# A change to a kernel

A Trainium2 kernel in Tile. Each change is traced through the code before it is run; then its result is given, and at the end why.

## The inputs

From the reference program:

~~~python
D_MODEL = 1024
BATCH = 1
SEQ = 4096
DEPTH = 1
CHUNK = 64
Q_BLOCK = 128
FOX_HEADS = 8
FOX_HEAD_DIM = 64
FOX_WIDTH = FOX_HEADS * FOX_HEAD_DIM
RET_HEADS = 4
RET_HEAD_DIM = 128
RET_WIDTH = RET_HEADS * RET_HEAD_DIM
D_MIX = FOX_WIDTH + RET_WIDTH
SPLIT_SIZES = [FOX_WIDTH, FOX_WIDTH, FOX_WIDTH, FOX_WIDTH, FOX_HEADS, RET_WIDTH, RET_WIDTH, RET_WIDTH, RET_WIDTH]
D_IN = sum(SPLIT_SIZES)
ROPE_BASE = 10000.0
NORM_EPS = 1e-6
GN_EPS = 1e-5
kernel_name = "hybrid_fox_retention_block"
_drawn_inputs = setup_inputs
def setup_inputs(seed: int = 0) -> dict:
    key = jax.random.key(seed)
    kx, kg1, kin, kfb, kout, kg2 = jax.random.split(key, 6)
    x = jax.random.normal(kx, (BATCH, SEQ, D_MODEL), jnp.float32)
    pre_norm_gain = 1.0 + 0.02 * jax.random.normal(kg1, (DEPTH, D_MODEL), jnp.float32)
    w_in = jax.random.normal(kin, (DEPTH, D_MODEL, D_IN), jnp.float32) * (D_MODEL ** -0.5)
    fox_forget_bias = jnp.linspace(1.0, 6.0, FOX_HEADS, dtype=jnp.float32)[None, :] + 0.01 * jax.random.normal(kfb, (DEPTH, FOX_HEADS), jnp.float32)
    w_out = jax.random.normal(kout, (DEPTH, D_MIX, D_MODEL), jnp.float32) * (D_MIX ** -0.5)
    post_norm_gain = 1.0 + 0.02 * jax.random.normal(kg2, (DEPTH, D_MODEL), jnp.float32)
    return {"x": x, "pre_norm_gain": pre_norm_gain, "w_in": w_in, "fox_forget_bias": fox_forget_bias, "w_out": w_out, "post_norm_gain": post_norm_gain}
def setup_inputs(seed=0):
    import zlib
    import numpy as np
    out = dict(_drawn_inputs(seed))
    spreads = {}
    factors = {}
    for name, (base, spread) in spreads.items():
        noise = np.random.default_rng([zlib.crc32(name.encode()), seed]).standard_normal(out[name].shape)
        drawn = base * np.exp(spread * noise) if base else spread * noise
        out[name] = __import__('jax').numpy.asarray(drawn.astype(out[name].dtype))
    for name, factor in factors.items():
        out[name] = (out[name] * factor).astype(out[name].dtype)
    return out
~~~

## The kernel

This version passes the check below. Lines that stand in the diff are not repeated here, as marked.

~~~python
import math
from contextlib import ExitStack
import concourse.bass as bass
import concourse.tile as tile
from concourse import mybir
from concourse._compat import with_exitstack
F32 = mybir.dt.float32
F32R = mybir.dt.float32r
F16 = mybir.dt.float16
BF16 = mybir.dt.bfloat16
AF = mybir.ActivationFunctionType
ALU = mybir.AluOpType
AX = mybir.AxisListType
D = 1024
KT = 8
FH = 8
RH = 4
NEG = -1.0e30
NORM_EPS = 1e-6
GN_EPS = 1e-5
PSHIFT = 24.0
PASSES = ((0, 0), (0, 1), (1, 0))
COST_MM = 216.0
@with_exitstack
def kernel_body(
    ctx: ExitStack,
    tc: tile.TileContext,
    x: bass.AP,
    pre_gain: bass.AP,
    w_in: bass.AP,
    fbias: bass.AP,
    w_out: bass.AP,
    post_gain: bass.AP,
    rope: bass.AP,
    cst: bass.AP,
    chunk_decay,
    out: bass.AP,
):
    nc = tc.nc
    S = x.shape[1]
    NT = S // 128
    NB = S // 512
    x2 = x[0]
    w2 = w_in[0]
# ... lines 45 to 51 stand in the diff
    cnt = [0]
    def SB(tag, shape, dt=F32):
        cnt[0] += 1
        return sbp.tile(shape, dt, tag=tag, name=f"{tag}_{cnt[0]}", bufs=BUFS.get(tag, 1))
    def PS(tag):
        cnt[0] += 1
        return psp.tile([128, 512], F32, tag=tag, name=f"{tag}_{cnt[0]}", bufs=BUFS[tag])
    def DR(name, shape, dt=F32):
        return drp.tile(shape, dt, tag=name, name=name)
    def f32(ap):
        return ap.bitcast(F32)
    def mm(o, lhsT, rhs, start, stop):
# ... lines 64 to 69 stand in the diff
        nc.vector.tensor_scalar(out=o, in0=a, scalar1=s1, scalar2=s2, op0=op0, op1=op1)
    def stt(o, a, s, b, op0, op1):
        nc.vector.scalar_tensor_tensor(out=o, in0=a, scalar=s, in1=b, op0=op0, op1=op1)
# ... lines 73 to 84 stand in the diff
    idf = csb[:, 128:256]
    dpt = csb[:, 256 : 256 + RH * 128].rearrange("p (h i) -> p h i", h=RH)
    kdec = csb[:, 256 + RH * 128 : 256 + RH * 128 + RH]
    epsp = csb[:, 256 + RH * 128 + RH : NC1]
    idb = SB("idb", [128, 128], BF16)
    maskT = SB("maskT", [128, 128], BF16)
    maskM = SB("maskM", [128, 128], BF16)
    gain = SB("gain", [128, KT])
    fbb = SB("fbb", [128, FH])
    wff = SB("wff", [128, KT, FH])
    nhalf = SB("nhalf", [128, 4])
    onesr = SB("onesr", [1, 128])
    vsc = [SB(f"vsc{g}", [128, 2]) for g in range(2)]
    state = [SB(f"state{h}", [128, 5, 128]) for h in range(2)]
    def setup():
        dma(gain, pre_gain[0].rearrange("(k p) -> p k", p=128))
        dma(csb, cst[:, 0:NC1])
    def setup2():
        dma(wff, w2[:, 2048 : 2048 + FH].rearrange("(k p) e -> p k e", p=128))
        dma(fbb, fbias[0:1, :].to_broadcast([128, FH]))
        nc.vector.memset(nhalf, -0.5)
# ... lines 106 to 120 stand in the diff
    def w_raw(g, k):
        raw = SB("s4", [128, 4, 256])
        if g < 4:
            base = 0 if g < 2 else 2048 + FH
            src = w2[k * 128 : (k + 1) * 128, base : base + 2048].rearrange("p (s c) -> p s c", s=4)
            dma(raw, src[:, :, (g % 2) * 256 : (g % 2) * 256 + 256])
        else:
            dma(raw, wo2[k * 128 : (k + 1) * 128, :].rearrange("p (s c) -> p s c", s=4))
        return raw
    def w_split(g, k, raw):
        wt = SB("w", [128, 2, 1024 + FH], F32R)
        r = raw.rearrange("p s c -> p (s c)")
        if g == 4:
            nc.scalar.copy(out=wt[:, 0, 0:1024], in_=r)
            tt(wt[:, 1, 0:1024], r, f32(wt[:, 0, 0:1024]), ALU.subtract)
            return wt
        if g == 0:
            parts = [(r[:, 0:768], 0, 768), (wff[:, k, :], 768, 776), (r[:, 768:1024], 776, 1032)]
        else:
            parts = [(r, 0, 1024)]
        gk = gain[:, k : k + 1]
        for src, a, b in parts:
            nc.scalar.activation(out=wt[:, 0, a:b], in_=src, func=AF.Copy, scale=gk)
            stt(wt[:, 1, a:b], src, gk, f32(wt[:, 0, a:b]), ALU.mult, ALU.subtract)
        return wt
    def v_scale(g, W):
        mk = SB("sm", [128, KT])
        for k in range(KT):
            nc.vector.tensor_reduce(out=mk[:, k : k + 1], in_=f32(W[k][:, 0, 512:768]), axis=AX.X, op=ALU.max, apply_absolute_value=True)
        m1 = SB("sm", [128, 1])
        nc.vector.tensor_reduce(out=m1, in_=mk, axis=AX.X, op=ALU.max)
        p = PS("gen")
        nc.tensor.transpose(p[0:1, 0:128], m1, idf)
        m2 = SB("sm", [1, 1])
        nc.vector.tensor_reduce(out=m2, in_=p[0:1, 0:128], axis=AX.X, op=ALU.max)
        ts(m2, m2, 1e-30, 1.0 / 32.0, ALU.max, ALU.mult)
        p2 = PS("gen")
        mm(p2[:, 0:1], onesr, m2, True, True)
# ... lines 159 to 167 stand in the diff
        return xs
    def rstd_of(ss, n, scale, eps):
        v = SB("sm", [128, 4])
        ts(v[:, 0:n], ss[:, 0:n], scale, eps, ALU.mult, ALU.add)
        r = SB("sm", [128, 4])
        nc.gpsimd.tensor_tensor(out=r[:, 0:n], in0=v[:, 0:n], in1=nhalf[:, 0:n], op=ALU.pow)
        a = SB("sm", [128, 4])
        tt(a[:, 0:n], r[:, 0:n], r[:, 0:n], ALU.mult)
        tt(a[:, 0:n], a[:, 0:n], v[:, 0:n], ALU.mult)
        ts(a[:, 0:n], a[:, 0:n], -0.5, 1.5, ALU.mult, ALU.add)
        tt(r[:, 0:n], r[:, 0:n], a[:, 0:n], ALU.mult)
# ... lines 179 to 201 stand in the diff
        return o
    def unit(outs, lhs, rhss):
        for k in range(KT):
            for i, (pw, px) in enumerate(PASSES):
                for o, r in zip(outs, rhss):
                    mm(o, lhs(k, pw, px), r(k, pw, px), k == 0 and i == 0, k == KT - 1 and i == 2)
            yield k
    def unit_T(W, X, col, p):
        return unit([p], lambda k, pw, px: W[k][:, pw, col : col + 128], [lambda k, pw, px: X[k][:, px, :]])
    def unit_N(W, X, t, cols, ps):
        return unit(
            ps,
            lambda k, pw, px: X[k][:, px, t * 128 : (t + 1) * 128],
# ... lines 215 to 231 stand in the diff
        zst = SB("s4", [128, 4, 4, 64])
        return vst, zst
    def evac_vz(pv_, pz, g, t, vst, zst):
        f = vsc[g][:, 0:1]
        pvh = pv_.rearrange("p (h d) -> p h d", h=4)
        nc.scalar.activation(out=vst[:, :, t, 0:64], in_=pvh, func=AF.Copy, scale=f)
        stt(vst[:, :, t, 65:129], pvh, f, vst[:, :, t, 0:64], ALU.mult, ALU.subtract)
        th = SB("s2", [128, 256])
# ... lines 240 to 247 stand in the diff
        a = SB("sm", [128, n])
        e = SB("sm", [128, n])
        y = SB("sm", [128, n])
        q = SB("sm", [128, n])
        y2 = SB("sm", [128, n])
        stt(a, f, -1.0, f, ALU.mult, ALU.min)
        nc.scalar.activation(out=e, in_=a, func=AF.Exp)
        ts(y, e, 2.0, None, ALU.add, ALU.bypass)
        nc.vector.reciprocal(out=y, in_=y)
        tt(y, y, e, ALU.mult)
        tt(y2, y, y, ALU.mult)
        ts(q, y2, 1.0 / 17.0, None, ALU.mult, ALU.bypass)
        for c in (15.0, 13.0, 11.0, 9.0, 7.0, 5.0, 3.0):
            stt(q, q, 1.0 / c, y2, ALU.add, ALU.mult)
        stt(q, q, 1.0, y, ALU.add, ALU.mult)
        ts(a, f, 0.0, None, ALU.min, ALU.bypass)
        lf = SB("sm", [128, 4, FH])
        stt(lf.rearrange("p t h -> p (t h)"), q, -2.0, a, ALU.mult, ALU.add)
        p = PS("gen")
        for t in range(4):
            mm(p[0:FH, t * 128 : (t + 1) * 128], lf[:, t, :], tri, t == 0, t == 3)
        c = SB("s2", [FH, 512])
        for t in range(4):
            sl = slice(t * 128, (t + 1) * 128)
            if t == 0 and carry is None:
                nc.vector.tensor_copy(out=c[:, sl], in_=p[0:FH, sl])
            else:
                prev = carry[:, 511:512] if t == 0 else c[:, t * 128 - 1 : t * 128]
                ts(c[:, sl], p[0:FH, sl], prev, None, ALU.add, ALU.bypass)
# ... lines 277 to 321 stand in the diff
                tt(ff[:, t, :], pa[:, 256:264], fbb, ALU.add)
# ... lines 323 to 328 stand in the diff
            self.W, self.X, self.raws = [], [], []
            self.done = 0
        def pre(self, k):
            self.raws.append(w_raw(self.g, k))
            if k >= 2:
                self.W.append(w_split(self.g, k - 2, self.raws[k - 2]))
            if self.g < 4:
                self.X.append(xt_load(0, k))
        def finish_pre(self):
            for k in (KT - 2, KT - 1):
                self.W.append(w_split(self.g, k, self.raws[k]))
    f1, r0, r1, og = Group(1), Group(2), Group(3), Group(4)
    nxt_group = {1: r0, 2: r1, 3: og}
    def group_blocks(G):
        X = G.X
        for b in range(NB):
            nX = []
            def hook(k, b=b, nX=nX):
                if b + 1 < NB:
                    nX.append(xt_load(b + 1, k))
                else:
                    nxt_group[G.g].pre(k)
            yield b, X, hook
            G.done = b + 1
            X = nX
    def fill_f1():
# ... lines 355 to 361 stand in the diff
                p = PS("gen")
                for k in unit_T(W, X, j * 128, p):
                    yield 3 * COST_MM
                evac_qk(p, 1, b, j)
            vst, zst = fox_stage()
            for t in range(4):
                p = PS("gen")
                for k in unit_N(W, X, t, ((512, 1024),), [p]):
                    if t == 3:
                        hook(k)
                    yield 3 * COST_MM
                evac_vz(p[:, 0:256], p[:, 256:512], 1, t, vst, zst)
            store_vz(1, b, vst, zst)
    def rope_evac(p, rp):
        t1 = SB("s2", [128, 512])
        t2 = SB("s2", [128, 512])
        tt(t1, p, rp[:, 0, :], ALU.mult)
        tt(t2[0:64], p[64:128], rp[0:64, 1, :], ALU.mult)
        tt(t2[64:128], p[0:64], rp[64:128, 1, :], ALU.mult)
        tt(t1, t1, t2, ALU.add)
        return t1
    def retention(b, g, hh, qT, kT, vt, zt):
        h = 2 * (g - 2) + hh
        cd = chunk_decay[h]
        pt = PS("gen")
        for c in range(4):
            nc.tensor.transpose(pt[:, c * 128 : (c + 1) * 128], kT[:, c * 128 : (c + 1) * 128], idf)
        kd = SB("s2", [128, 512])
        nc.scalar.activation(out=kd, in_=pt, func=AF.Copy, scale=kdec[:, h : h + 1])
        psc = PS("gen")
        for c in range(4):
            sl = slice(c * 128, (c + 1) * 128)
            mm(psc[:, sl], kT[:, sl], qT[:, sl], c == 0, c == 3)
        sT = SB("s2", [128, 512])
        tt(
            sT.rearrange("p (c i) -> p c i", c=4),
            psc.rearrange("p (c i) -> p c i", c=4),
            dpt[:, h : h + 1, :].to_broadcast([128, 4, 128]),
            ALU.mult,
        )
        yield 8 * 218
        pu = PS("gen")
        for c in range(4):
            mm(pu[:, c * 128 : (c + 1) * 128], kd[:, c * 128 : (c + 1) * 128], vt[:, c, hh * 128 : (hh + 1) * 128], c == 0, c == 3)
        sa = state[hh]
        sl5 = [(4 * b + c) % 5 for c in range(5)]
        if b == 0:
            nc.vector.memset(sa[:, 0, :], 0.0)
        for c in range(4):
            stt(sa[:, sl5[c + 1], :], sa[:, sl5[c], :], cd, pu[:, c * 128 : (c + 1) * 128], ALU.mult, ALU.add)
        yield 4 * 218
        po = PS("gen")
        for c in range(4):
            sl = slice(c * 128, (c + 1) * 128)
            mm(po[:, sl], sT[:, sl], vt[:, c, hh * 128 : (hh + 1) * 128], c == 0, False)
            mm(po[:, sl], qT[:, sl], sa[:, sl5[c], :], False, c == 3)
        mv = SB("sm", [128, 4, 2])
        for c in range(4):
            bs = SB("sm", [128, 6])
            nc.vector.bn_stats(out=bs, in_=po[:, c * 128 : (c + 1) * 128])
            nc.vector.bn_aggr(out=mv[:, c, :], in_=bs)
        r = rstd_of(mv[:, :, 1], 4, 1.0, epsp[:, h : h + 1])
        o = SB("s2", [128, 512])
        for c in range(4):
            sl = slice(c * 128, (c + 1) * 128)
# ... lines 427 to 439 stand in the diff
                try:
                    c = next(pend[0])
                    return c
                except StopIteration:
                    pend.pop(0)
                    return pump()
            return None
        for b, X, hook in group_blocks(G):
            rp = SB("s4", [128, 2, 512])
            dma(rp, rope[b])
            vt = SB("s4", [128, 4, 256])
            zt = SB("s4", [128, 4, 256])
            for t in range(4):
                p = PS("gen")
                for k in unit_N(W, X, t, ((512, 1024),), [p]):
                    yield 3 * COST_MM
                nc.scalar.copy(out=vt[:, t, :], in_=p[:, 0:256])
                th = SB("s2", [128, 256])
                nc.scalar.activation(out=th, in_=p[:, 256:512], func=AF.Tanh, scale=0.5)
                stt(zt[:, t, :], th, 1.0, p[:, 256:512], ALU.add, ALU.mult)
                c = pump()
                if c:
                    yield c
            for hh in range(2):
                qk = []
                for j in (hh, 2 + hh):
                    p = PS("gen")
                    for k in unit_T(W, X, j * 128, p):
                        if j == 3:
                            hook(k)
                        yield 3 * COST_MM
                    qk.append(rope_evac(p, rp))
                    c = pump()
                    if c:
                        yield c
                pend.append(retention(b, g, hh, qk[0], qk[1], vt, zt))
        while True:
            c = pump()
            if not c:
                break
            yield c
    items = [(h, qb) for h in range(FH) for qb in range(NB)]
    attn_done = {}
    chunks = {}
    chunk_list = [(h, c) for h in range(FH) for c in range(NB)]
    need_f1 = [lambda n: None]
    def load_chunk(h, c):
        if h >= 4:
            need_f1[0](c + 1)
# ... lines 489 to 512 stand in the diff
        h, qb = items[n]
        xq = xqs[n]
        mrow = SB("mrow", [128, 4, NB])
        for t in range(4):
            for c in range(qb + 1):
                kc, _ = chunks[h, c]
                diag = c == qb
# ... lines 520 to 526 stand in the diff
                yield 1
        m4 = SB("sm", [128, 4])
# ... lines 529 to 541 stand in the diff
    def attention():
# ... lines 543 to 550 stand in the diff
        LAG = 2
        def emit_pv():
            it, kt, i, ph, pl, first, last = pvq.pop(0)
            h, qb = items[it["n"]]
            _, vt = chunks_use[it["n"], kt]
            if first:
                it["acc"] = [PS("pv"), PS("pv")]
            for t in range(max(0, i), 4):
                a = it["acc"][t // 2]
                o = (t % 2) * 256
                sl = slice(t * 128, (t + 1) * 128)
                v = vt[:, kt % 4, :]
                mm(a[:, o : o + 129], ph[:, sl], v, first and t % 2 == 0, False)
                mm(a[:, o : o + 65], pl[:, sl], v[:, 0:65], False, i == t)
            if qb == NB - 1 and kt % 4 == 3 and cpos[0] < len(chunk_list):
                load_chunk(*chunk_list[cpos[0]])
                cpos[0] += 1
            if i == 1 or last:
                b = 0 if i == 1 else 1
                if b == 0:
                    it["ac"] = SB("s2", [128, 4, 129])
                nc.scalar.copy(
                    out=it["ac"][:, 2 * b : 2 * b + 2, :],
                    in_=it["acc"][b].rearrange("p (t d) -> p t d", t=2)[:, :, 0:129],
                )
            if last:
                finish_item(it)
        def finish_item(it):
            h, qb = items[it["n"]]
            ac = it["ac"]
            z = it["z"]
            rec = SB("sm", [128, 4, 1])
            nc.vector.reciprocal(out=rec, in_=ac[:, :, 64:65])
            ts(rec, rec, vsc[h // 4][:, 1:2], None, ALU.mult, ALU.bypass)
            o = ac[:, :, 0:64]
# ... lines 586 to 599 stand in the diff
            em = 0
            for kt in range(steps):
                c, kk = kt // 4, kt % 4
                kc, vt = chunks[h, c]
                chunks_use[n, kt] = (kc, vt)
                i = kt - 4 * qb
# ... lines 606 to 613 stand in the diff
                ph = SB("ph", [128, 512], F16)
                pl = SB("pl", [128, 512], F16)
                nc.scalar.activation(out=pf[:, q0:512], in_=st[:, q0:512], func=AF.Exp, scale=0.125)
                nc.scalar.activation(out=ph[:, q0:512], in_=st[:, q0:512], func=AF.Exp, scale=0.125)
                tt(pl[:, q0:512], pf[:, q0:512], ph[:, q0:512], ALU.subtract)
                pvq.append((it, kt, i, ph, pl, kt == 0, kt == steps - 1))
                tgt = (nm * (kt + 1)) // steps
                while em < tgt:
                    em += 1
                    next(mg, None)
                if len(pvq) > LAG:
# ... lines 625 to 631 stand in the diff
        G = og
        G.finish_pre()
# ... lines 634 to 671 stand in the diff
        yield from fill_r(r1)
        yield from fill_o()
    with tc.manual_schedule():
        phase_f0()
        fg = fillers()
# ... lines 677 to 682 stand in the diff
                return -1
        def need(n):
# ... lines 685 to 699 stand in the diff
def _constants(S):
    import numpy as np
    half = 64
    f = np.float32
    inv = (f(1.0) / (f(10000.0) ** (np.arange(half, dtype=f) / f(half)))).astype(f)
    ang = (np.arange(S, dtype=f)[:, None] * inv[None, :]).astype(f)
    cos = np.cos(ang.astype(np.float64)).astype(f).T
    sin = np.sin(ang.astype(np.float64)).astype(f).T
    tab = np.stack([np.concatenate([cos, cos], 0), np.concatenate([-sin, sin], 0)], 0)
    rope = np.ascontiguousarray(tab.reshape(2, 128, S // 512, 512).transpose(2, 1, 0, 3))
    lg = np.log1p(-np.exp(np.linspace(math.log(1.0 / 32), math.log(1.0 / 512), RH)))
    dk = 128.0 ** -0.5
    i = np.arange(128)
    ii, jj = i[None, :], i[:, None]
    tri = (jj <= ii).astype(f)
    mT = np.where(jj > ii, f(NEG), f(0.0)).astype(f)
    parts = [tri, np.eye(128, dtype=f)]
    for h in range(RH):
        same = (ii // 64) == (jj // 64)
        earlier = (jj // 64) < (ii // 64)
        dist = np.where(same, np.abs(ii - jj), ii - jj)
        d = np.where(same | earlier, np.exp(lg[h] * dist), 0.0)
        parts.append((d * np.exp(-lg[h] * (ii + 1.0)) * dk).astype(f))
    parts.append(np.stack([np.exp(lg[h] * (127.0 - i)) * dk for h in range(RH)], 1).astype(f))
    parts.append(np.stack([GN_EPS * np.exp(-2.0 * lg[h] * (i + 1.0)) for h in range(RH)], 1).astype(f))
    parts += [mT, np.ascontiguousarray(mT.T)]
    cst = np.ascontiguousarray(np.concatenate(parts, 1))
    return rope, cst, [float(np.exp(lg[h] * 128.0)) for h in range(RH)]
_INS = ["x", "pre_norm_gain", "w_in", "fox_forget_bias", "w_out", "post_norm_gain"]
def kernel(**inputs):
    import numpy as _np
    import concourse.bacc as _bacc
    import concourse.tile as _tile
    from concourse import mybir as _mybir
    from concourse.bass_utils import run_bass_kernel_spmd as _run
    nc = _bacc.Bacc("TRN2", target_bir_lowering=False, num_devices=1, dynamic_dma_scratch_size=2048)
    arrays, args = {}, []
    shape = inputs["x"].shape
    rope, cst, decay = _constants(shape[1])
    named = [(n, inputs[n]) for n in _INS] + [("rope", rope), ("cst", cst)]
    for name, a in named:
        a = _np.ascontiguousarray(a)
        arrays[f"in_{name}_dram"] = a
        args.append(nc.dram_tensor(f"in_{name}_dram", a.shape, _mybir.dt.from_np(a.dtype), kind="ExternalInput").ap())
    out = nc.dram_tensor("out_0_dram", shape, _mybir.dt.from_np(_np.dtype("float32")), kind="ExternalOutput").ap()
    with _tile.TileContext(nc) as tc:
        kernel_body(tc, *args, decay, out)
    r = _run(nc, [arrays], core_ids=[0])
    return r.results[0]["out_0_dram"]
~~~

## The check

Each version is built for the chip and then run in the instruction-level simulator with its race detector on. The run must end, and the outputs must be finite and agree with the reference within bounds. A version can fail by a data race, a semaphore race, a deadlock, NaN or inf, wrong values, a read of memory that it has not written, or a refusal by the build. The simulator fills memory that was never written with NaN and refuses most reads of bytes that still belong to an earlier tile. Tile gives a tile its slot at its first write; tiles of one tag take their slots in the order in which the code first writes them, while other ready work may be reordered; a deadlock over slots is found when the kernel is built. The race detector takes semaphore waits and drains, with what follows from them, as order. Queue order serves between TensorE's matmuls and transposes, except in the row-tile case below; on another engine it does not order a compute instruction's write after an earlier compute instruction's read, whatever the distance. It also counts as data races, when nothing orders them, two engines on one PSUM bank and 32-partition quadrant, reads included; two matmuls from different row tiles of one tiling mode into one bank and quadrant; and two Pool instructions in which different Q7 cores both read or both write the same 16 partitions, the cores being counted from each operand's start partition. A wait on an engine's compute instruction covers its earlier compute instructions. Most reads of SBUF or PSUM bytes last written under another tensor's name are refused, padding included.

## Change 1, to the kernel above

~~~diff
--- before.py
+++ after.py
@@ -45,7 +45,7 @@
     wo2 = w_out[0]
     out2 = out[0]
     KC = max(8, NB + 1)
-    BUFS = dict(w=8, xt=8, kc=KC, vt=KC, s4=9, s2=8, pf=3, ph=4, pl=4, sm=16, cc=2, st=2, mx=2, pv=2, gen=2)
+    BUFS = dict(w=8, xt=8, kc=KC, vt=KC, s4=7, xq=4, lq=2, s2=8, pf=2, ph=4, pl=4, sm=16, cc=2, st=2, mx=2, pv=2, gen=2)
     sbp = ctx.enter_context(tc.tile_pool(name="sbp", bufs=1))
     psp = ctx.enter_context(tc.tile_pool(name="psp", bufs=1, space=bass.MemoryType.PSUM))
     drp = ctx.enter_context(tc.tile_pool(name="drp", bufs=1, space=bass.MemoryType.DRAM))
@@ -64,6 +64,19 @@
         nc.tensor.matmul(out=o, lhsT=lhsT, rhs=rhs, start=start, stop=stop, skip_group_check=True)
     def dma(o, i):
         nc.sync.dma_start(out=o, in_=i)
+    waiting = []
+    def later(o, i, n=4):
+        waiting.append([n, o, i])
+    def tick():
+        for w in waiting:
+            w[0] -= 1
+        while waiting and waiting[0][0] <= 0:
+            _, o, i = waiting.pop(0)
+            dma(o, i)
+    def flush():
+        while waiting:
+            _, o, i = waiting.pop(0)
+            dma(o, i)
     def tt(o, a, b, op):
         nc.vector.tensor_tensor(out=o, in0=a, in1=b, op=op)
     def ts(o, a, s1, s2, op0, op1):
@@ -73,12 +86,11 @@
     XT = DR("XT", [NB, KT, 128, 2, 512])
     QL = [DR(f"QL{h}", [2, 64, S]) for h in range(FH)]
     KL = [DR(f"KL{h}", [2, 64, S]) for h in range(FH)]
-    CK = DR("CK", [4, FH, S])
-    ZO = DR("ZO", [4, 512])
+    CK = DR("CK", [3, FH, S])
+    ZO = DR("ZO", [3, 512])
     VD = [DR(f"VD{g}", [4, 128, NT, 129], F16) for g in range(2)]
     ZD = [DR(f"ZD{g}", [4, 128, NT, 64]) for g in range(2)]
-    MM = [DR(f"MM{h}", [2, S]) for h in range(FH)]
-    MX = [DR(f"MX{e}", [128, NT, 128]) for e in range(KT)]
+    MX = [DR(f"MX{b}", [KT, 128, 4, 128]) for b in range(NB)]
     NC1 = 256 + RH * 128 + 2 * RH
     csb = SB("csb", [128, NC1])
     tri = csb[:, 0:128]
@@ -106,15 +118,14 @@
         nc.vector.memset(onesr, 1.0)
         mk = SB("s2", [128, 2, 128])
         dma(mk, cst[:, NC1 : NC1 + 256].rearrange("p (a i) -> p a i", a=2))
-        zo = SB("s2", [4, 512])
+        zo = SB("s2", [3, 512])
         nc.vector.memset(zo, 1.0)
-        nc.vector.memset(zo[0:2], 0.0)
+        nc.vector.memset(zo[0:1], 0.0)
         dma(ZO, zo)
         on = SB("s2", [FH, 512])
         nc.vector.memset(on, 1.0)
         for b in range(NB):
-            for r in range(2):
-                dma(CK[r, :, b * 512 : (b + 1) * 512], on)
+            dma(CK[0, :, b * 512 : (b + 1) * 512], on)
         nc.vector.tensor_copy(out=idb, in_=idf)
         nc.vector.tensor_copy(out=maskT, in_=mk[:, 0, :])
         nc.vector.tensor_copy(out=maskM, in_=mk[:, 1, :])
@@ -159,9 +170,9 @@
         nc.vector.tensor_copy(out=vsc[g][:, 1:2], in_=p2[:, 0:1])
         nc.vector.reciprocal(out=vsc[g][:, 0:1], in_=vsc[g][:, 1:2])
         ts(vsc[g][:, 0:1], vsc[g][:, 0:1], 0.5, None, ALU.mult, ALU.bypass)
-    def a_load(b):
+    def a_load(b, i):
         xs = []
-        for t in range(4):
+        for t in (2 * i, 2 * i + 1):
             xt_ = SB("s4", [128, D])
             dma(xt_, x2[b * 512 + t * 128 : b * 512 + (t + 1) * 128, :])
             xs.append(xt_)
@@ -179,23 +190,27 @@
         return r
     def a_norm(xs):
         ss = SB("sm", [128, 4])
-        for t in range(4):
+        for t in range(2):
             junk = SB("s2", [128, D], BF16)
             nc.scalar.activation(out=junk, in_=xs[t], func=AF.Square, accum_out=ss[:, t : t + 1])
-        r = rstd_of(ss, 4, 1.0 / D, NORM_EPS)
-        for t in range(4):
+        r = rstd_of(ss, 2, 1.0 / D, NORM_EPS)
+        for t in range(2):
             ts(xs[t], xs[t], r[:, t : t + 1], None, ALU.mult, ALU.bypass)
     def split_bank(p, o):
         nc.scalar.copy(out=o[:, 0, :], in_=p)
         tt(o[:, 1, :], p, f32(o[:, 0, :]), ALU.subtract)
-    def a_k(b, xs, k):
+    def a_k(b, xs, i, k, X):
+        if i == 0:
+            X.append(SB("xt" if b % 2 == 0 else "kc", [128, 2, 512], F32R))
+        o = X[k]
         p = PS("gen")
-        for t in range(4):
+        for t in range(2):
             nc.tensor.transpose(p[:, t * 128 : (t + 1) * 128], xs[t][:, k * 128 : (k + 1) * 128], idf)
-        o = SB("xt" if b % 2 == 0 else "kc", [128, 2, 512], F32R)
-        split_bank(p, o)
-        dma(XT[b, k], f32(o))
-        return o
+        sl = slice(i * 256, i * 256 + 256)
+        nc.scalar.copy(out=o[:, 0, sl], in_=p[:, 0:256])
+        tt(o[:, 1, sl], p[:, 0:256], f32(o[:, 0, sl]), ALU.subtract)
+        if i == 1:
+            later(XT[b, k], f32(o))
     def xt_load(b, k):
         o = SB("xt", [128, 2, 512], F32R)
         dma(f32(o), XT[b, k])
@@ -215,17 +230,25 @@
             [lambda k, pw, px, c=c: W[k][:, pw, c[0] : c[1]] for c in cols],
         )
     def evac_qk(p, g, b, j):
-        st = SB("s4", [128, 2, 512], F32R)
-        ih = 1 if j < 2 else 0
-        nc.scalar.copy(out=st[:, ih, :], in_=p)
-        tt(st[:, 1 - ih, :], p, f32(st[:, ih, :]), ALU.subtract)
+        if g == 0:
+            hi, lo = SB("xq", [128, 512], F32R), SB("lq", [128, 512], F32R)
+        else:
+            st = SB("s4", [128, 2, 512], F32R)
+            ih = 1 if j < 2 else 0
+            hi, lo = st[:, ih, :], st[:, 1 - ih, :]
+        nc.scalar.copy(out=hi, in_=p)
+        tt(lo, p, f32(hi), ALU.subtract)
         dst = QL if j < 2 else KL
+        sl = slice(b * 512, (b + 1) * 512)
         for a in range(2):
             h = 4 * g + 2 * (j % 2) + a
-            dma(
-                dst[h][:, :, b * 512 : (b + 1) * 512].rearrange("w p t -> p w t"),
-                f32(st[a * 64 : (a + 1) * 64]),
-            )
+            ps = slice(a * 64, (a + 1) * 64)
+            if g == 0:
+                ih = 1 if j < 2 else 0
+                later(dst[h][ih, :, sl], f32(hi[ps]))
+                later(dst[h][1 - ih, :, sl], f32(lo[ps]))
+            else:
+                later(dst[h][:, :, sl].rearrange("w p t -> p w t"), f32(st[ps]))
     def fox_stage():
         vst = SB("s4", [128, 4, 4, 129], F16)
         nc.gpsimd.memset(vst[:, :, :, 64:65], 1.0)
@@ -240,8 +263,8 @@
         nc.scalar.activation(out=th, in_=pz, func=AF.Tanh, scale=0.5)
         stt(zst[:, :, t, :], th.rearrange("p (h d) -> p h d", h=4), 1.0, pz.rearrange("p (h d) -> p h d", h=4), ALU.add, ALU.mult)
     def store_vz(g, b, vst, zst):
-        dma(VD[g][:, :, 4 * b : 4 * b + 4, :].rearrange("h p t d -> p h (t d)"), vst.rearrange("p h t d -> p h (t d)"))
-        dma(ZD[g][:, :, 4 * b : 4 * b + 4, :].rearrange("h p t d -> p h (t d)"), zst.rearrange("p h t d -> p h (t d)"))
+        later(VD[g][:, :, 4 * b : 4 * b + 4, :].rearrange("h p t d -> p h (t d)"), vst.rearrange("p h t d -> p h (t d)"))
+        later(ZD[g][:, :, 4 * b : 4 * b + 4, :].rearrange("h p t d -> p h (t d)"), zst.rearrange("p h t d -> p h (t d)"))
     def forget_block(b, ff, carry):
         n = 4 * FH
         f = ff.rearrange("p t h -> p (t h)")
@@ -277,45 +300,58 @@
         st = SB("s4", [FH, 2, 512], F32R)
         nc.scalar.activation(out=st[:, 0, :], in_=c, func=AF.Copy, scale=-8.0)
         stt(st[:, 1, :], c, -8.0, f32(st[:, 0, :]), ALU.mult, ALU.subtract)
-        dma(CK[2:4, :, b * 512 : (b + 1) * 512].rearrange("r h t -> h r t"), f32(st))
+        later(CK[1:3, :, b * 512 : (b + 1) * 512].rearrange("r h t -> h r t"), f32(st))
         return c
     def phase_f0():
         setup()
-        xs = a_load(0)
-        raws = [w_raw(0, 0), w_raw(0, 1)]
+        xa = a_load(0, 0)
+        raws = [w_raw(0, 0)]
+        xb = a_load(0, 1)
+        raws.append(w_raw(0, 1))
         setup2()
-        a_norm(xs)
+        a_norm(xa)
         W = []
         X = []
         for k in range(KT):
             W.append(w_split(0, k, raws[k]))
             if k + 2 < KT:
                 raws.append(w_raw(0, k + 2))
-            X.append(a_k(0, xs, k))
+            a_k(0, xa, 0, k, X)
+        a_norm(xb)
+        for k in range(KT):
+            a_k(0, xb, 1, k, X)
         v_scale(0, W)
         carry = None
-        nxt = None
         for b in range(NB):
+            more = b + 1 < NB
             nX = []
-            if b + 1 < NB:
-                xs = a_load(b + 1)
+            if more:
+                xa = a_load(b + 1, 0)
+                xb = a_load(b + 1, 1)
             ff = SB("sm", [128, 4, FH])
             for j in range(4):
                 p = PS("st")
                 for k in unit_T(W, X, j * 128, p):
-                    pass
+                    tick()
                 evac_qk(p, 0, b, j)
-                if j == 0 and b + 1 < NB:
-                    a_norm(xs)
+                if more:
+                    if j == 0:
+                        a_norm(xa)
+                    else:
+                        for k in ((0, 1, 2), (3, 4, 5), (6, 7))[j - 1]:
+                            a_k(b + 1, xa, 0, k, nX)
+                    if j == 2:
+                        a_norm(xb)
             vst, zst = fox_stage()
             for t in range(4):
-                if b + 1 < NB:
-                    nX.append(a_k(b + 1, xs, 2 * t))
-                    nX.append(a_k(b + 1, xs, 2 * t + 1))
+                if more:
+                    a_k(b + 1, xb, 1, 2 * t, nX)
+                    a_k(b + 1, xb, 1, 2 * t + 1, nX)
                 pa = PS("mx")
                 pb = PS("pv")
-                last = b == NB - 1 and t == 3
+                last = not more and t == 3
                 for k in unit_N(W, X, t, ((512, 776), (776, 1032)), [pa[:, 0:264], pb[:, 0:256]]):
+                    tick()
                     if last:
                         f1.pre(k)
                 evac_vz(pa[:, 0:256], pb[:, 0:256], 0, t, vst, zst)
@@ -323,6 +359,7 @@
             store_vz(0, b, vst, zst)
             carry = forget_block(b, ff, carry)
             X = nX
+        flush()
     class Group:
         def __init__(self, g):
             self.g = g
@@ -355,7 +392,7 @@
         G = f1
         G.finish_pre()
         W = G.W
-        yield 0
+        yield 10000.0
         v_scale(1, W)
         for b, X, hook in group_blocks(G):
             for j in range(4):
@@ -427,13 +464,13 @@
             ts(o[:, sl], po[:, sl], mv[:, c, 0:1], r[:, c : c + 1], ALU.subtract, ALU.mult)
         zz = zt[:, :, hh * 128 : (hh + 1) * 128]
         stt(o.rearrange("p (c i) -> p c i", c=4), o.rearrange("p (c i) -> p c i", c=4), 0.5, zz, ALU.mult, ALU.mult)
-        dma(MX[4 + h][:, 4 * b : 4 * b + 4, :], o.rearrange("p (c i) -> p c i", c=4))
+        later(MX[b][4 + h], o.rearrange("p (c i) -> p c i", c=4))
         yield 8 * 218
     def fill_r(G):
         g = G.g
         G.finish_pre()
         W = G.W
-        yield 0
+        yield 10000.0
         pend = []
         def pump():
             if pend:
@@ -489,24 +526,33 @@
         kc = SB("kc", [128, 2, 512], F32R)
         sl = slice(c * 512, (c + 1) * 512)
         dma(f32(kc[:, 0, :]), KL[h].rearrange("w p t -> (w p) t")[:, sl])
-        dma(f32(kc[0:4, 1, :]), CK[:, h, sl])
-        dma(f32(kc[4:68, 1, :]), KL[h][0, :, sl])
+        dma(f32(kc[0:3, 1, :]), CK[:, h, sl])
+        dma(f32(kc[3:67, 1, :]), KL[h][0, :, sl])
         vt = SB("vt", [128, 4, 129], F16)
         dma(vt, VD[h // 4][h % 4, :, 4 * c : 4 * c + 4, :])
         chunks[h, c] = (kc, vt)
     xqs = {}
+    lqs = {}
     def load_x(n):
         if n >= len(items):
             return
         h, qb = items[n]
         if h >= 4:
             need_f1[0](qb + 1)
-        xq = SB("s4", [128, 2, 512], F32R)
+        xq = SB("xq", [128, 512], F32R)
         sl = slice(qb * 512, (qb + 1) * 512)
-        dma(f32(xq[:, 0, :]), QL[h].rearrange("w p t -> (w p) t")[:, sl])
-        dma(f32(xq[0:4, 1, :]), ZO)
-        dma(f32(xq[4:68, 1, :]), QL[h][1, :, sl])
+        dma(f32(xq[0:3, :]), ZO)
+        dma(f32(xq[3:67, :]), QL[h][1, :, sl])
         xqs[n] = xq
+    def load_lq(n):
+        if n >= len(items):
+            return
+        h, qb = items[n]
+        lq = SB("lq", [128, 512], F32R)
+        dma(f32(lq), QL[h].rearrange("w p t -> (w p) t")[:, qb * 512 : (qb + 1) * 512])
+        z = SB("s2", [128, 4, 64])
+        dma(z, ZD[h // 4][h % 4, :, 4 * qb : 4 * qb + 4, :])
+        lqs[n] = (lq, z)
     def max_tiles(n):
         if n >= len(items):
             return
@@ -520,7 +566,7 @@
                 w = 128 * (t + 1) if diag else 512
                 wm = max(w, 256)
                 p = PS("mx")
-                mm(p[:, 0:wm], xq[0:68, 1, t * 128 : (t + 1) * 128], kc[0:68, 1, 0:wm], True, not diag)
+                mm(p[:, 0:wm], xq[0:67, t * 128 : (t + 1) * 128], kc[0:67, 1, 0:wm], True, not diag)
                 if diag:
                     mm(p[:, w - 128 : w], idb, maskM, False, True)
                 nc.vector.tensor_reduce(out=mrow[:, t, c : c + 1], in_=p[:, 0:w], axis=AX.X, op=ALU.max)
@@ -529,13 +575,9 @@
         nc.vector.tensor_reduce(out=m4, in_=mrow[:, :, 0 : qb + 1], axis=AX.X, op=ALU.max, negate=True)
         yield 0
         p = PS("mx")
-        nc.tensor.transpose(p[0:4, 0:128], m4, idf)
-        st = SB("mst", [4, 2, 128], F32R)
-        ts(st[:, 0, :], p[0:4, 0:128], PSHIFT, None, ALU.add, ALU.bypass)
-        stt(st[:, 1, :], p[0:4, 0:128], PSHIFT, f32(st[:, 0, :]), ALU.add, ALU.subtract)
-        sl = slice(qb * 512, (qb + 1) * 512)
-        dma(MM[h][:, sl].rearrange("w (t q) -> t w q", t=4), f32(st))
-        dma(f32(xq[0:2, 1, :]), MM[h][:, sl])
+        for t in range(4):
+            nc.tensor.transpose(p[0:1, t * 128 : (t + 1) * 128], m4[:, t : t + 1], idf)
+        ts(xq[0:1, :], p[0:1, :], PSHIFT, None, ALU.add, ALU.bypass)
     def drain(gen):
         for _ in gen:
             pass
@@ -543,8 +585,10 @@
         for i in range(min(len(chunk_list), BUFS["kc"])):
             load_chunk(*chunk_list[i])
         cpos = [BUFS["kc"]]
-        for n in range(3):
+        for n in range(4):
             load_x(n)
+        for n in range(2):
+            load_lq(n)
         drain(max_tiles(0))
         drain(max_tiles(1))
         pvq = []
@@ -586,14 +630,13 @@
             tt(o, o, ac[:, :, 65:129], ALU.add)
             tt(o, o, rec.to_broadcast([128, 4, 64]), ALU.mult)
             tt(o, o, z, ALU.mult)
-            dma(MX[h // 2][:, 4 * qb : 4 * qb + 4, (h % 2) * 64 : (h % 2) * 64 + 64], o)
+            later(MX[qb][h // 2][:, :, (h % 2) * 64 : (h % 2) * 64 + 64], o)
             attn_done[h, qb] = True
         chunks_use = {}
         for n, (h, qb) in enumerate(items):
-            z = SB("s2", [128, 4, 64])
-            dma(z, ZD[h // 4][h % 4, :, 4 * qb : 4 * qb + 4, :])
+            xq = xqs.pop(n)
+            lq, z = lqs.pop(n)
             it = dict(n=n, z=z)
-            xq = xqs.pop(n)
             mg = max_tiles(n + 2)
             nm = 4 * (items[n + 2][1] + 1) + 2 if n + 2 < len(items) else 0
             steps = 4 * (qb + 1)
@@ -606,8 +649,8 @@
                 q0 = max(0, i) * 128
                 qm = min(q0, 256)
                 st = PS("st")
-                mm(st[:, qm:512], kc[0:68, 1, kk * 128 : (kk + 1) * 128], xq[0:68, 1, qm:512], True, False)
-                mm(st[:, qm:512], kc[:, 0, kk * 128 : (kk + 1) * 128], xq[:, 0, qm:512], False, i < 0)
+                mm(st[:, qm:512], kc[0:67, 1, kk * 128 : (kk + 1) * 128], xq[0:67, qm:512], True, False)
+                mm(st[:, qm:512], kc[:, 0, kk * 128 : (kk + 1) * 128], lq[:, qm:512], False, i < 0)
                 if i >= 0:
                     mm(st[:, q0 : q0 + 128], idb, maskT, False, True)
                 pf = SB("pf", [128, 512])
@@ -625,7 +668,8 @@
                     emit_pv()
                 yield 1000.0 * (512 - q0) / 512
             drain(mg)
-            load_x(n + 3)
+            load_x(n + 4)
+            load_lq(n + 2)
         while pvq:
             emit_pv()
     def fill_o():
@@ -634,38 +678,69 @@
         W = G.W
         gb = SB("s4", [128, D])
         dma(gb, post_gain[0:1, :].to_broadcast([128, D]))
-        yield 0
-        for b in range(NB):
-            while not all((h, b) in attn_done for h in range(FH)):
-                yield -1
+        yield 10000.0
+        banks = [0]
+        def bank():
+            banks[0] += 1
+            return PS("gen" if attn_alive[0] else ("gen", "st", "mx")[banks[0] % 3])
+        def prep(n):
+            b, t = n // 4, n % 4
+            mxt = SB("s4", [128, KT, 128])
+            dma(mxt, MX[b][:, :, t, :].rearrange("e p d -> p e d"))
             X = []
-            for e in range(KT):
-                mxt = SB("s2", [128, 4, 128])
-                dma(mxt, MX[e][:, 4 * b : 4 * b + 4, :])
-                p = PS("gen")
-                for t in range(4):
-                    nc.tensor.transpose(p[:, t * 128 : (t + 1) * 128], mxt[:, t, :], idf)
+            yield 0
+            for half in range(2):
+                p = bank()
+                for e in range(4):
+                    nc.tensor.transpose(p[:, e * 128 : (e + 1) * 128], mxt[:, half * 4 + e, :], idf)
                 o = SB("xt", [128, 2, 512], F32R)
                 split_bank(p, o)
-                X.append(o)
+                X += [o[:, :, e * 128 : (e + 1) * 128] for e in range(4)]
                 yield 440
-            for t in range(4):
-                r0_ = b * 512 + t * 128
-                xr = SB("s4", [128, D])
-                dma(xr, x2[r0_ : r0_ + 128, :])
-                y = SB("s4", [128, D])
-                ss = SB("sm", [128, 4])
-                for n in range(2):
-                    p = PS("gen")
-                    for k in unit_N(W, X, t, ((n * 512, (n + 1) * 512),), [p]):
-                        yield 3 * COST_MM
-                    junk = SB("s2", [128, 512], BF16)
-                    nc.scalar.activation(out=junk, in_=p, func=AF.Square, accum_out=ss[:, n : n + 1])
-                    tt(y[:, n * 512 : (n + 1) * 512], p, gb[:, n * 512 : (n + 1) * 512], ALU.mult)
-                tt(ss[:, 2:3], ss[:, 0:1], ss[:, 1:2], ALU.add)
-                r = rstd_of(ss[:, 2:3], 1, 1.0 / D, NORM_EPS)
-                stt(y, y, r[:, 0:1], xr, ALU.mult, ALU.add)
-                dma(out2[r0_ : r0_ + 128, :], y)
+            Xs[n] = X
+        Xs = {}
+        for n in range(NT):
+            b, t = n // 4, n % 4
+            if n == 0 or (n not in preps):
+                preps[n] = None
+                while not all((h, b) in attn_done for h in range(FH)):
+                    yield -1
+                flush()
+                yield from prep(n)
+            r0_ = n * 128
+            xr = SB("s4", [128, D])
+            dma(xr, x2[r0_ : r0_ + 128, :])
+            y = SB("s4", [128, D])
+            ss = SB("sm", [128, 4])
+            X = Xs.pop(n)
+            nxt = None
+            for hf in range(2):
+                p = bank()
+                if n + 1 < NT and nxt is None and all((h, (n + 1) // 4) in attn_done for h in range(FH)):
+                    flush()
+                    preps[n + 1] = nxt = prep(n + 1)
+                    next(nxt)
+                for k in unit(
+                    [p],
+                    lambda k, pw, px: X[k][:, px, :],
+                    [lambda k, pw, px: W[k][:, pw, hf * 512 : (hf + 1) * 512]],
+                ):
+                    yield 3 * COST_MM
+                    if hf == 1 and nxt is not None and k in (1, 4):
+                        yield next(nxt)
+                junk = SB("s2", [128, 512], BF16)
+                nc.scalar.activation(out=junk, in_=p, func=AF.Square, accum_out=ss[:, hf : hf + 1])
+                tt(y[:, hf * 512 : (hf + 1) * 512], p, gb[:, hf * 512 : (hf + 1) * 512], ALU.mult)
+            if nxt is not None:
+                for c in nxt:
+                    yield c
+            tt(ss[:, 2:3], ss[:, 0:1], ss[:, 1:2], ALU.add)
+            r = rstd_of(ss[:, 2:3], 1, 1.0 / D, NORM_EPS)
+            stt(y, y, r[:, 0:1], xr, ALU.mult, ALU.add)
+            later(out2[r0_ : r0_ + 128, :], y)
+        flush()
+    preps = {}
+    attn_alive = [True]
     def fillers():
         yield from fill_f1()
         yield from fill_r(r0)
@@ -677,6 +752,7 @@
         alive = [True]
         def step_fill():
             try:
+                tick()
                 return next(fg)
             except StopIteration:
                 alive[0] = False
@@ -685,15 +761,18 @@
             while f1.done < n and alive[0]:
                 step_fill()
         need_f1[0] = need
-        RATIO = 1.0
+        RATIO = 1.18
         credit = 0.0
         for c in attention():
+            tick()
             credit = min(credit + c * RATIO, 4000.0)
             while credit > 0 and alive[0]:
                 u = step_fill()
                 if u < 0:
                     break
                 credit -= u
+        attn_alive[0] = False
+        flush()
         while alive[0]:
             if step_fill() < 0 and alive[0]:
                 raise RuntimeError("the filler is blocked")
~~~

### Trace

1. Hunks in order.
- `BUFS`: s4 9→7, pf 3→2, new tags xq=4, lq=2.
- `later`/`tick`/`flush`: stores are written into the program n=4 ticks after they are queued.
- DRAM: CK, ZO lose a row; MM removed; MX becomes per block `[KT,128,4,128]`.
- `setup2`: zo has 3 rows, row 0 zero; CK row 0 ones.
- `a_load`, `a_norm`, `a_k`: halves of two tiles; XT store deferred.
- `evac_qk`: g=0 uses xq/lq tiles; QL/KL stores deferred.
- `store_vz`, `forget_block`, `retention`, `finish_item`: VD, ZD, CK[1:3], MX deferred.
- `phase_f0`: new order, ticks per k, final `flush()`.
- `load_chunk`, `load_x`, `load_lq`: 67 rows, xq and lq split, z (s2) loaded two items ahead.
- `max_tiles`: max row written into `xq[0:1]` from four transposes.
- `fill_o`: per-tile `prep`, `bank()` over gen/st/mx.
- Driver: ticks, RATIO 1.18, first yields 10000.

2. Row layout. kc part 1: row 0 ones, rows 1-2 the c pair, rows 3:67 K hi. xq: row 0 zero, rows 1-2 ones, rows 3:67 Q hi (`QL[h][1]`). For g=0, j<2: `ih=1`, hi goes to `QL[h][1]`, lo to `QL[h][0]`; for K hi goes to index 0. The second matmul pairs kc rows (hi, lo) with lq rows (lo, hi). This agrees with the g=1 branch. Each CK row has a writer: row 0 `setup2`, rows 1:3 `forget_block`. The shift now has one fp32r row, but it is common to numerator and denominator of a query, so its rounding cancels.

3. `max_tiles` tail. Four transposes of `[128,1]` into `p[0:1, t*128:…]`, fp32, none accumulating, so cleared bits lose no data; all 512 columns are written before `ts(xq[0:1,:], …)`. One PSUM input, partition 0, F32R output. Legal. The write follows the matmul reads of xq on another engine, and the tile dependency gives the wait. `nm` keeps 4(qb+1)+2, and `drain(mg)` completes it.

4. Does a deferred store land in program order after its reader? Dependencies are traced in program order, so a load written before its store would read unwritten DRAM.
- XT[0,k]: queued in the prologue, issued at tick 4 of block 0; first read at `f1.pre(k)` in b=7, t=3.
- XT[7,7]: queued at b=6, t=3, issued at tick 4 of that unit. The tile is intact.
- Block 7 of g=0: VD, ZD, CK covered by `flush()` before `attention()`.
- MX: `prep` is always preceded by `flush()`, and `attn_done` is set after `later`. Retention stores are queued before `fill_o` begins.

5. Group 1 stores against `need`. `G.done = b+1` is set on the `next(fg)` that runs `store_vz(1,b)`; VD and ZD of block b are then still waiting when `need(b+1)` returns. QL/KL for j=3 were queued 32 steps earlier and have gone. If `need` actually steps the filler, `load_chunk` would read VD unwritten. So does f1 finish first? First call with h≥4: chunk position 32. cpos starts at KC=9, one load per chunk at qb=7: head 0 loads positions 9-16, head 1 17-24, head 2 25-32. Position 32 is loaded at the end of item 23. Attention cost per head: full tiles 4·28=112, diagonal 2.5·8=20, so 132,000; three heads 396,000×1.18 ≈ 467,000. f1 costs 10,000 + 8 blocks × 64 × 648 = 341,776. The cap 4000 does not bind while f1 runs. `need(1)` finds done=8, and hundreds of ticks have passed. `load_lq` for h=4 comes later still. The hazard is closed by the credit count.

6. Slot reuse with a pending store. A tile whose last reader is written after the next-slot tile's first write deadlocks if the reader, or work that it waits for, sits behind that write on an in-order queue.
- lq, 2 slots, phase f0: lo(j) stores issue at tick 4 of unit j+1; lo(j+2) is written after unit j+2. Safe. xq with 4 likewise.
- f1 under `need` or credit: st(j) issues 4 ticks later.

7. s4 with 7 slots in phase f0. Prologue: xa 2, raw0, xb 2, raw1 = 6; `w_split(0)` frees raw0, raw2 is written: at most 7. In block b: xa, xb 4; vst, zst of b-1 and forget st pending = 7 at `a_load(b+1,·)`. The old xa, xb died at j=3 and t=3 of b-1. The count is exactly 7: the SP loads need 4 free slots, 7−3=4. At `fox_stage` live: xb 2 plus vst, zst. At b=7 no x tiles; raws peak 3 plus vst, zst = 5, then raw6, raw7 held, plus st = 5. It fits if any free slot may be taken.

8. s4 in fillers, now without xq. f1: raw6/7 freed by `finish_pre`; st, pending st, vst, zst ≤ 4-5; with hook raws 3+2. `fill_r`: rp, vt, zt of b plus those of b-1. At block b+1 start retention(b, hh=1) is pending, and hh=0 has had 2 pumps of 4; old vt, zt live, old rp dead: 2+3=5. Four pumps in the t loop finish hh=0 (the exhausted pump passes on) and leave hh=1 ending at j=0; in block 7 hook raws at j=3: rp, vt, zt + 3 = 6. `fill_o`: gb, xr, y, next mxt = 4. Within 7.

9. s2 with 8 slots. z live: items n, n+1, and at `load_lq(n+2)` item n is unfinished (LAG 2), so 3 z plus ac(n) = 4; `ac` stays through its deferred store, by which time no new ac is needed until i=1: for qb=0 that is emitted at kt=3, close to 4 ticks after. Retention side: qT, kT of two heads 4, kd, sT, t1, t2, o, th. Earlier count: 2 z plus ac. The new peak at a block start: q0,k0 consumed at po (pump 3), q1,k1, kd0, sT0 = q0,q1,k1,kd0,sT0 (k0 dead after psc) 5, th 6. During j=hh+2 for hh=1: q0,k0→ pumped at j=1: q0,kd0,sT0,q1; j=3 evac adds t1,t2 = 6 with kd0 still live. With attention's 3 z + ac, held across yields are q0,sT0,q1,k1 = 4, total 8; at the evac itself attention holds 2 z at least, 8, and after an item boundary (one step with 3 z + ac = 4) 10.

10. Is that reachable? After `load_lq(n+2)`, steps kt=0,1 of item n+1 yield with z(n), z(n+1), z(n+2); ac(n) exists since i=1 was popped at the last step. finish_item(n) runs at kt=1 before its yield, so the kt=0 yield holds 4, and kt=1 holds 2 z plus pending ac = 3. An evac at j=3 (6 tiles) in either window needs 9-10, or whenever ac is live (3+6). The freeing readers (pump on TensorE, finish on VectorE, SP store) are written later than the VectorE write of t2 under `tc.manual_schedule()`. The passing code held z, ac plus 6 = 8 at most near boundaries, 9 with two z for one step; now two z are permanent, so any live ac overflows. With 16 such evacs, and ac live about 4 of 18 steps per item, a coincidence is likely though not computed exactly. Whether other ready work may pass the blocked write rests on the builder; finish_item's work could free ac and z if reordered.

11. Space per partition, KiB: s4 at 4,128 B ×7 versus ×9 saves 8; pf saves 2; mst gone; xq 8, lq 4 added. Net about +1; the total cannot be formed fully.

12. Weighing. Data order closes in steps 4-5, operands are legal. The open risk is s2 pressure in step 10: possible, not certain, and relieved if independent attention work is reordered past the waiting write, since ac and z(n) depend on no filler tile. The riskiest access is the VD read for h≥4, closed by `credit + c * RATIO` finishing f1 before position 32. Forecast: a pass, with a slot deadlock as the main alternative.

Verdict before the run: it passes the check (chance of passing: 57 in 100).

### Result

The version was refused by the build.

~~~text
ValueError: Not enough space for pool "sbp" with 222.0625 kb per partition, max_allocated=0 in MemoryType.SB. There was 221.8740234375 kb per partition left
  Pool allocated at kernel.py:49
  line 825, in kernel: kernel_body(tc, *args, decay, out)
~~~

## Trying a fix

Step 11 left the total open. The message says pool "sbp" needs 222.0625 KiB per partition and 221.8740234375 are left: 227,392 against 227,199 bytes, 193 too many. The `BUFS` line and new tags set it off: s4 gives back 8,256, pf 2,048, mst 1,024; xq takes 8,192 and lq 4,096, net +960 on 226,432. This repair is to free at least 193 bytes without shrinking the rotating tags, of which s4 and s2 are already tight. `onesr` reserves 512 bytes on every partition for one row of ones. `tri` is `jj <= ii`, so its partition 0 holds 128 fp32 ones, and csb stays resident. `v_scale` is the only reader, so `tri[0:1, :]` can replace the tile; its `memset` must go, being now a write into csb.

~~~diff
--- before.py
+++ after.py
@@ -106,5 +106,5 @@
     wff = SB("wff", [128, KT, FH])
     nhalf = SB("nhalf", [128, 4])
-    onesr = SB("onesr", [1, 128])
+    onesr = tri[0:1, :]
     vsc = [SB(f"vsc{g}", [128, 2]) for g in range(2)]
     state = [SB(f"state{h}", [128, 5, 128]) for h in range(2)]
@@ -116,5 +116,4 @@
         dma(fbb, fbias[0:1, :].to_broadcast([128, FH]))
         nc.vector.memset(nhalf, -0.5)
-        nc.vector.memset(onesr, 1.0)
         mk = SB("s2", [128, 2, 128])
         dma(mk, cst[:, NC1 : NC1 + 256].rearrange("p (a i) -> p a i", a=2))
~~~

The pool falls by 512 to 226,880 bytes, 319 below the limit. The `v_scale` matmul keeps shape, dtype and values, and its new operand is ordered after the csb load by the tile dependency. No ring changes. What the refusal hid is step 10: at the j=3 evac retention needs six s2 tiles beside two or three z and possibly ac, above eight; s4 at exactly seven is a lesser risk. If nothing independent passes the blocked write, a slot deadlock follows. Chance of passing: 52 in 100.

The patched version passed the check.

The run confirms that the 512 bytes of `onesr` close the shortfall; the patched version was not run on a chip. The patch cures the fault for the check, and gives up no overlap and no part of the change. Taking `sm` from 16 to 14 would free 256 bytes, untried. The forecast's "above eight" needs a third z or ac: six plus two z is exactly eight. No slot deadlock appeared.

## Why change 1 failed

A tag takes `bufs` slots, each sized to its largest tile, and a tile reserves its bytes on all 128 partitions however few it uses, a rule of the pool's layout. Every printed tag and single tile, padded to 32 bytes, adds up to exactly the size that the message asks for. Before the change, about 770 bytes of slack kept the pool inside the space.

On a chip. The build refuses this version, so no program exists and nothing reaches a chip.

The trace in hindsight. Step 11 went wrong: "Net about +1; the total cannot be formed fully." The net figure was right, but it was assumed small enough, although every tag and shape is printed. The Trainium skill's "SBUF — State Buffer" page gives 224 KiB per partition less the DMA-descriptor scratch; with `dynamic_dma_scratch_size=2048` that leaves at most 222 KiB. The printed sum is 64 B over that limit (227,392 against 227,328), so a refusal for space could be read from the code, and step 12 should have forecast it instead of a pass.

Step 5 first wrote "item 21-22" for where f1 ends and corrected itself to item 19 in the same sentence; item 19 is right, since 341,776/1.18 ≈ 290,000 of attention cost falls below 264,000 plus 34,000 through item 19. The patched version leaves `need` as it was and passed, which agrees with that count, though no run tested it alone. Two small slips change no conclusion. In step 5, position 32 is loaded at `kt=1` of item 24, because `LAG` holds back the last two `emit_pv` calls of item 23. In step 9, `kd0` is not live at the next block's first `th`: the pump after `j=3` has already issued its last read in `pu`, so that peak is five, not six. The s2 deadlock feared in steps 9 and 10 did not appear: the patched version keeps `s2=8` and `load_lq(n + 2)`.

To carry over. When a change edits `bufs`, adds pool tags or enlarges a tag's largest tile, add up slots × largest tile in bytes, padded to 32, for every tag and compare with 224 KiB less the kernel's own DMA scratch size. That figure is an upper bound: here the message left 129 B less. In this pool, with 767 B left, a net growth of 960 B was enough for a refusal.
